# A change to a kernel

A Trainium2 kernel in raw Bass. Each change is traced through the code before it is run; then its result is given, and at the end why.

## The inputs

From the reference program:

~~~python
D_MODEL = 1024
BATCH = 1
SEQ = 512
DEPTH = 1
HEAD_DIM = 64
D_MIX = D_MODEL
N_HEADS_A = (D_MIX // 2) // HEAD_DIM
N_KV_A = 2
N_HEADS_B = (D_MIX // 2) // HEAD_DIM
DILATED_CONFIGS = ((128, 1), (512, 4), (2048, 16))
Q_BLOCK = 128
GRID_W = 64
ROPE_THETA = 10000.0
D_FF = 2816
EPS = 1e-6
NEG_INF = -1e30
A_Q = N_HEADS_A * HEAD_DIM
A_KV = N_KV_A * HEAD_DIM
B_QKV = N_HEADS_B * HEAD_DIM
QKV_COLS = A_Q + 2 * A_KV + 3 * B_QKV
QKV_SPLITS = (A_Q, A_Q + A_KV, A_Q + 2 * A_KV, A_Q + 2 * A_KV + B_QKV, A_Q + 2 * A_KV + 2 * B_QKV)
DEPTH_2 = 2
A_HEADS = 4
A_QK_DIM = 64
A_V_DIM = 2 * A_QK_DIM
A_QK_COLS = A_HEADS * 2 * A_QK_DIM
A_WIDTH = A_HEADS * A_V_DIM
ROPE_THETA_2 = 500000.0
ROPE_DIM = A_QK_DIM // 4
NEG_INF_2 = -1e30
C_WIDTH = 512
CONV_WIDTH = 3
R_HEADS = 4
R_QK_DIM = 64
R_V_DIM = 2 * R_QK_DIM
R_QK_COLS = R_HEADS * R_QK_DIM
R_WIDTH = R_HEADS * R_V_DIM
R_CHUNK = 128
RET_THETA = 10000.0
N_BRANCH = 3
BRANCH_WIDTH = 512
IN_COLS = sum(SPLIT_SIZES)
def setup_inputs(seed=0):
    out = dict(first_inputs(seed))
    for name, value in second_inputs(seed + 1).items():
        if name != "x":
            out[name + "_2"] = value
    return out
def setup_inputs(seed=0):
    import zlib
    import numpy as np
    out = dict(_drawn_inputs(seed))
    spreads = {}
    factors = {'ffn1_post_g': 3.504,
     'mix_post_g': 3.168,
     'q_norm_g': 6.005,
     'k_norm_g': 5.891,
     'ffn2_pre_g': 5.113,
     'ffn2_post_g': 6.965,
     'norm_g_2': 6.168,
     'attn_lambda_2': 2.84,
     'attn_subln_g_2': 200.0,
     'final_norm_g_2': 158.902}
    for name, (base, spread) in spreads.items():
        noise = np.random.default_rng([zlib.crc32(name.encode()), seed]).standard_normal(out[name].shape)
        drawn = base * np.exp(spread * noise) if base else spread * noise
        out[name] = __import__('jax').numpy.asarray(drawn.astype(out[name].dtype))
    for name, factor in factors.items():
        out[name] = (out[name] * factor).astype(out[name].dtype)
    return out
~~~

## The kernel

This version passes the check below. Parts that the changes do not touch are left out, as marked.

~~~python
import math
from contextlib import ExitStack
import numpy as np
import concourse.bass as bass
from concourse import mybir
ALU = mybir.AluOpType
ACT = mybir.ActivationFunctionType
AX = mybir.AxisListType
F32 = mybir.dt.float32
F32R = mybir.dt.float32r
BF16 = mybir.dt.bfloat16
P = 128
SEQ = 512
NC = SEQ // P
D = 1024
KD = D // P
FF = 2816
KF = FF // P
HD = 64
EPS = 1e-6
RING = 6
LEAD = 4
TAIL = 4
SLAB = 1024
# ... lines 25 to 34 left out
S_FFN = [0, N_IN + N_DOWN + N_QKV + N_OUT]
# ... lines 36 to 85 left out
def slab_slots():
    beside = {S_QKV: RING + 2, S_FFN[1]: RING, S_LAYER0: RING + 2, S_LAYER0 + N_LAYER: RING + 2}
    slot_of, turn_of, freed_by, users = [], [], [], [[] for _ in range(RING + 4)]
    for s in range(N_SLABS):
        first = next((b for b in beside if s in (b + 2, b + 3)), None)
# ... lines 91 to 101 left out
def build(nc, x, ffn1_pre_g, ffn1_post_g, ffn1_w_gate, ffn1_w_up, ffn1_w_down, mix_pre_g, mix_post_g,
# ... lines 103 to 105 left out
    with ExitStack() as ctx:
# ... lines 107 to 119 left out
        x_tok = put("x_tok", [NC, D])
# ... lines 121 to 126 left out
        raw_slots = [w_raw[:, i, :] for i in range(RING)]
        lo_slots = [w_lo[:, i, :] for i in range(RING)]
        hi_slots = [w_hi[:, i, :] for i in range(RING)]
        gains_at = place[0]
        g_pre = put("g_pre", [D])
# ... lines 132 to 139 left out
        xn = put("xn", [2, D])
# ... lines 141 to 145 left out
        def on(name, shape, kb, dtype=F32):
# ... lines 147 to 227 left out
        for i, off in enumerate((48, 64, 0, 8)):
            spot = area + 1024 * off
            raw_slots.append(at(f"x_raw{i}", [SLAB], F32, spot)[:, :])
            lo_slots.append(at(f"x_lo{i}", [SLAB], F32R, spot)[:, :])
            hi_slots.append(at(f"x_hi{i}", [SLAB], F32R, spot + 4 * SLAB)[:, :])
        bank = [ctx.enter_context(nc.psum_tensor(f"bank{i}", [P, SEQ], F32)) for i in range(8)]
        def f32(t):
            return t.bitcast(F32)
# ... lines 236 to 239 left out
        ss_x, root_x, inv_x = (col(123), col(124)), (col(125), col(126)), (col(5), col(6))
# ... lines 241 to 255 left out
            return col(114 + 2 * par + comp, n)
        sub_a = stat[:, 8:56]
        def sem(name):
            return ctx.enter_context(nc.semaphore(name))
# ... lines 260 to 265 stand in the diff
        tabs1_in, tabs2_in = sem("tabs1_in"), sem("tabs2_in")
        swap_in, swap_ready, count_in = sem("swap_in"), sem("swap_ready"), sem("count_in")
        decay_in = sem("decay_in")
        ident_ready = sem("ident_ready")
# ... lines 270 to 275 left out
        x_half, inv_ready, xn_half = sem("x_half"), sem("inv_ready"), sem("xn_half")
        rtx_done = sem("rtx_done")
        xn_ready = sem("xn_ready")
        tr_done = sem("tr_done")
        xth_done, xtl_done = sem("xth_done"), sem("xtl_done")
        tg_done = sem("tg_done")
        act_step, dve_step, pool_step = sem("act_step"), sem("dve_step"), sem("pool_step")
        out_done = sem("out_done")
# ... lines 284 to 318 left out
        slot_of, turn_of, freed_by = slab_slots()
# ... lines 320 to 356 left out
        def _(sp):
            def load(s, shape, src):
                if freed_by[s] > 0:
                    sp.wait_ge(w_used, freed_by[s])
                if s in (S_OUT1 + 4, S_OUT1 + 5):
                    sp.wait_ge(pv_done, STEPS // 2)
                dst = raw_slots[slot_of[s]][:, 0:shape[0] * shape[1]].rearrange("p (k n) -> p k n", k=shape[0])
                sp.dma_start(dst, src).then_inc(raw_in[slot_of[s]], 16)
            def gain(dst, src, done):
                sp.dma_start(dst[:, :], src.broadcast_to([P, D])).then_inc(done, 16)
# ... lines 367 to 386 left out
            def load_x(c):
                sp.dma_start(x_tok[:, c, :], x_v[:, c, :]).then_inc(x_in[c], 16)
# ... lines 389 to 391 left out
            def first_between(i):
                if i in (1, 2):
                    load_x(1 + i)
                if i == 5:
                    gain(g_post, ffn1_post_g, post_in)
                    sp.wait_ge(xn_ready, 4)
# ... lines 398 to 401 left out
            for g, (c0, width) in enumerate(QKV_GROUPS):
# ... lines 403 to 406 left out
                if g == 1:
                    sp.wait_ge(w_used, S_QKV)
                    sp.dma_start(rope1_sb[:, :, :], rope1).then_inc(tabs1_in, 16)
                    sp.dma_start(qk_gain[:, 0, :], q_norm_g.broadcast_to([P, HD])).then_inc(tabs1_in, 16)
                    sp.dma_start(qk_gain[:, 1, :], k_norm_g.broadcast_to([P, HD])).then_inc(tabs1_in, 16)
            for j in range(UNITS):
# ... lines 413 to 415 left out
                if j == 1:
                    sp.dma_start(swap_sb[:, :], swap).then_inc(swap_in, 16)
                    sp.dma_start(cos_t[:, :], rope_t[:, 0, :]).then_inc(swap_in, 16)
                    sp.dma_start(sin_t[:, :], rope_t[:, 1, :]).then_inc(swap_in, 16)
                    sp.dma_start(log_cnt[:, :, :], log_count).then_inc(count_in, 16)
            s = S_OUT1
            for half in range(2):
                for kp in range(KD // 2):
                    if s == S_OUT1 + 6:
                        sp.wait_ge(mx_done, 2 * STEPS)
# ... lines 426 to 429 left out
            def second_between(i):
                if i == 5:
                    sp.wait_ge(xn_ready, 12)
# ... lines 433 to 435 left out
            for l in range(LAYERS):
                s = layer_start(l)
                wi, wb = tiles(w_in_2[l]), w_branch_2[l]
                for g, c0 in enumerate((AQ, AK, AV, AZ, RQK, RZ, RV)):
# ... lines 440 to 445 left out
                    if g == 1:
                        sp.wait_ge(w_used, layer_start(l))
                        sp.wait_ge(xtl_done, 8 * (4 + l))
                        sp.dma_start(rope2_sb[:, :, :], rope2).then_inc(tabs2_in, 16)
                        sp.dma_start(tri_sb[:, :], tri).then_inc(tabs2_in, 16)
                        sp.dma_start(sub_g[:, :], attn_subln_g_2[l:l + 1, :].broadcast_to([P, P]))\
                            .then_inc(tabs2_in, 16)
                        sp.dma_start(lam_in[:, :], attn_lambda_2[l:l + 1].rearrange("o a b -> o (a b)")
                                     .broadcast_to([P, 4 * HD])).then_inc(tabs2_in, 16)
                        sp.dma_start(conv_w[:, :, :], conv_w_2[l]).then_inc(tabs2_in, 16)
                        sp.dma_start(decay_sb[:, :, :], decay).then_inc(decay_in, 16)
# ... lines 457 to 460 left out
                for jj in range(4):
                    for b in range(3):
                        for jh in range(2):
                            c0 = GATE + b * D + (2 * jj + jh) * P
# ... lines 465 to 468 left out
                    if jj == 0:
                        sp.wait_ge(r_a_done, 16 * (l + 1))
                        gain(g_pre, norm_g_2[1:2, :] if l == 0 else final_norm_g_2.rearrange("(o d) -> o d", o=1),
                             pre_in)
                out_loads(s, w_out_2[l])
            out_v = out.rearrange("o (c p) d -> p (o c) d", p=P)
            for c in range(NC):
                sp.wait_ge(xn_ready, 20 + c + 1)
                sl = slice(0, D) if c < NC - 1 else slice(512, D)
                sp.dma_start(out_v[:, c, sl], xn[:, c % 2, sl]).then_inc(out_done, 16)
                if c == 1:
                    sp.wait_ge(out_done, 32)
            sp.wait_ge(xn_half, 1)
            sp.dma_start(out_v[:, NC - 1, 0:512], xn[:, 1, 0:512]).then_inc(out_done, 16)
            sp.wait_ge(out_done, 16 * (NC + 1))
        @block.gpsimd
        def _(pool):
            pool.memset(ident[:, :], 0.0).then_inc(pool_step, 1)
            pool.wait_ge(pool_step, 1)
            pool.affine_select(out=ident[:, :], in_=ident[:, :], compare_op=ALU.not_equal, fill=1.0, base=0,
                               pattern=[[-1, P]], channel_multiplier=1).then_inc(ident_ready, 1)
            def lows(a, b):
                for s in range(a, b):
                    pool.wait_ge(hi_ready, s + 1)
                    i = slot_of[s]
                    pool.tensor_tensor(lo_slots[i], raw_slots[i], f32(hi_slots[i]), ALU.subtract).then_inc(lo_ready, 1)
# ... lines 495 to 500 left out
            def out_low(pair):
                hi, lo = head_out(pair)
                pool.wait_ge(ohi_done, pair + 1)
                pool.tensor_tensor(lo, o_sum[:, pair % 2, :], f32(hi), ALU.subtract).then_inc(olo_done, 1)
            def normalise(k):
                pool.wait_ge(rd_done, k + 1)
                for e in range(2):
                    p = probs_of(k)[:, e, :]
                    pool.tensor_scalar(p, p, inv_sum(k, e), 1.0, ALU.mult, ALU.mult).then_inc(pn_done, 1)
            def unit_sum(j):
                pool.wait_ge(us_done, j + 1)
                pool.tensor_tensor(u_sum[:, :], u_cos[j][:, :], u_sin[:, :], ALU.add)\
                    .then_inc(un_done, 1)
            def unit_low(j):
# ... lines 515 to 522 stand in the diff
                if k % 4 == 2 and k >= 6:
                    out_low((k - 6) // 4)
                if k % 3 == 2 and 0 <= k // 3 < UNITS:
                    unit_sum(k // 3)
                if k % 3 == 0 and 1 <= k // 3 <= UNITS:
                    unit_low(k // 3 - 1)
                if k % 3 == 1 and k > 0:
                    lows(done, slabs_cast(k))
                    done = slabs_cast(k)
            for l in range(LAYERS):
                upto = layer_start(l) + N_PROJ_A + LEAD
                lows(done, upto)
                for i in range(16):
# ... lines 536 to 539 left out
                    pool.tensor_scalar(p, p, factor2(n % 2), 1.0, ALU.mult, ALU.mult).then_inc(pw_done, 1)
                    lows(upto + i, upto + i + 1)
                done = upto + 16
                conv = layer_start(l) + N_PROJ_A + N_PROJ_B
                for h in range(4):
                    upto = conv + 16 + h + h // 2
                    lows(done, upto)
                    done = upto
                    pool.wait_ge(rqh_done, 4 * l + h + 1)
                    pool.tensor_tensor(sq_lo[:, :], r_sq[:, :], f32(sq_hi[:, :]), ALU.subtract).then_inc(rql_done, 1)
            lows(done, N_SLABS)
        @block.scalar
        def _(act):
# ... lines 553 to 557 left out
            cast = [0]
            def highs(upto):
                for s in range(cast[0], min(upto, N_SLABS)):
                    i = slot_of[s]
                    act.wait_ge(raw_in[i], 16 * (turn_of[s] + 1))
                    act.activation(hi_slots[i], raw_slots[i], ACT.Copy).then_inc(hi_ready, 1)
                    cast[0] = s + 1
            def norm_f(b, c):
# ... lines 566 to 570 left out
                link(act.activation(junk[:, 512:D], bank[c][:, :], ACT.Square, accum_out=ss_b))
                link(act.activation(ss_f, ss_b, ACT.Identity, bias=m * EPS, scale=m / D))
                act.activation(root_f[c % 2], ss_a, ACT.Sqrt, bias=ss_f, scale=m / D).then_inc(rtf_done, 1)
            def norm_x(b, c):
                if b == 0:
                    act.wait_ge(x_in[c], 16)
                else:
                    act.wait_ge(x_done, 4 * (b - 1) + c + 1)
                if c >= 2 or b >= 1:
# ... lines 580 to 587 stand in the diff
            def boundary(b):
                first = norm_f if b in (1, 2, 3) else (lambda b, c: None)
                s = stage_end(b)
                highs(s + 2)
                first(b, 0)
                if b == 2:
                    highs(s + 4)
# ... lines 595 to 597 left out
                    take_high(b, 0)
                    norm_f(b, 2)
                    take_high(b, 1)
# ... lines 601 to 603 left out
                    take_high(b, 2)
                    take_high(b, 3)
                    return
                norm_x(b, 0)
                highs(s + 4)
                if b == 5:
                    norm_x(b, 1)
                    act.wait_ge(x_half, 1)
                    link(act.activation(junk[:, 0:512], x_tok[:, 3, 0:512], ACT.Square, accum_out=ss_a))
                    act.activation(ss_f, ss_a, ACT.Identity, bias=EPS, scale=1.0 / D)
                    norm_x(b, 2)
                    act.wait_ge(x_done, 24 - 4)
                    act.wait_ge(xn_ready, 22)
                    link(act.activation(junk[:, 512:D], x_tok[:, 3, 512:D], ACT.Square, accum_out=ss_b))
                    act.activation(root_x[1], ss_b, ACT.Sqrt, bias=ss_f, scale=1.0 / D).then_inc(rtx_done, 1)
                    act.wait_ge(inv_ready, 1)
                    act.activation(xn[:, 1, 0:512], xn[:, 1, 0:512], ACT.Copy, scale=inv_x[1]).then_inc(xn_half, 1)
                    return
                for c in range(NC):
                    if c + 1 < NC:
                        first(b, c + 1)
                    if b < 5:
                        take_high(b, c)
                    if c + 1 < NC:
                        norm_x(b, c + 1)
            def ffn(n):
                s0, f0 = S_FFN[n], KF * n
                def hidden_high(f):
                    act.wait_ge(h_done, f0 + 1 + f)
                    act.activation(h_hi[:, f, :], h_raw[:, f % 2, :], ACT.Copy).then_inc(hhi_done, 1)
                for f in range(KF):
                    act.wait_ge(w_used, s0 + 2 * f + 1)
# ... lines 636 to 639 left out
                    highs(s0 + 2 * f + LEAD + 1)
                    if f >= 1:
                        hidden_high(f - 1)
                    highs(s0 + 2 * f + LEAD + 2)
                hidden_high(KF - 1)
                highs(s0 + N_IN + N_DOWN)
            act.wait_ge(ident_ready, 1)
# ... lines 647 to 655 stand in the diff
            norm_x(0, 3)
            take_high(0, 2)
            take_high(0, 3)
            ffn(0)
            boundary(1)
            s = S_QKV
            highs(s + 6)
            for c in range(NC):
# ... lines 664 to 670 left out
                act.activation(qa_tok[:, c, :], bank[c][:, :], ACT.Copy).then_inc(qsq_done, 1)
                highs(s + 6 + min(c, 2))
                act.wait_ge(qss_done, c + 1)
                act.activation(q_root[:, 8 * c:8 * c + 8], q_ss[:, 8 * c:8 * c + 8], ACT.Sqrt, bias=EPS, scale=1.0 / HD)\
                    .then_inc(qrt_done, 1)
            def take_turned(u):
                src, (hi, _), is_q = unit(u)
                act.wait_ge(qt_done, u + 1)
                act.activation(hi, src[:, :], ACT.Copy, scale=0.125 if is_q else 1.0).then_inc(qkh_done, 1)
            for c in range(NC):
# ... lines 681 to 684 left out
                act.activation(kv_tok[:, c, :], bank[4 + c][:, 0:256], ACT.Copy).then_inc(kv_evac, 1)
            act.wait_ge(kv_evac, NC)
            act.activation(k_sq[:, :, :], kv_tok[:, :, 0:P], ACT.Square).then_inc(ksq_done, 1)
            highs(s + 9)
            act.activation(va_hilo[:, :, :, 0:HD], kv_tok[:, :, P:2 * P].rearrange("p c (h d) -> p c h d", h=2),
                           ACT.Copy).then_inc(vhi_done, 1)
            act.wait_ge(kss_done, 1)
            act.activation(k_root, k_ss, ACT.Sqrt, bias=EPS, scale=1.0 / HD).then_inc(krt_done, 1)
            act.wait_ge(swap_in, 48)
            act.activation(swap_r[:, :], swap_sb[:, :], ACT.Copy).then_inc(swap_ready, 1)
# ... lines 695 to 700 left out
            for c in range(NC):
# ... lines 702 to 705 left out
                act.activation(vb_hilo[c // 2][:, c % 2, :, 0:HD], bank[c][:, :].rearrange("p (h d) -> p h d", h=8),
                               ACT.Copy).then_inc(vhi_done, 1)
# ... lines 708 to 723 left out
            def unit_raw(j):
# ... lines 725 to 727 left out
                act.activation(u_hi[:, :], bank[0][:, :], ACT.Copy).then_inc(uh_done, 1)
            def unit_high(j):
                act.wait_ge(un_done, j + 1)
                act.activation(unit_home(j)[:, 0, :], u_sum[:, :], ACT.Copy).then_inc(unh_done, 1)
            def low_rows(v):
# ... lines 733 to 735 left out
                act.activation(o_low[0:HD, :], bank[7][HD:P, :], ACT.Copy).then_inc(olow_done, 1)
            def out_high(pair):
                act.wait_ge(osum_done, 2 * pair + 2)
                act.activation(head_out(pair)[0], o_sum[:, pair % 2, :], ACT.Copy).then_inc(ohi_done, 1)
# ... lines 740 to 760 left out
            for l in range(LAYERS):
# ... lines 762 to 765 left out
                def evacuate(g, dst):
                    for c in range(NC):
                        wait_group_chunk(act, l, g, c)
                        act.activation(dst(c), bank[4 * (g == 1) + c][:, :], ACT.Copy).then_inc(pj_evac, 1)
                def pair_high(t):
# ... lines 771 to 774 left out
                    act.activation(k_hi, kb, ACT.Copy).then_inc(t2h_done, 1)
                highs(s + 6)
                for c in range(NC):
# ... lines 778 to 781 left out
                    act.activation(qk2[:, c, 0:512], bank[c][:, :], ACT.Copy).then_inc(pj_evac, 1)
# ... lines 783 to 805 left out
                for i in range(18):
# ... lines 807 to 820 left out
                    if i == 16:
                        act.wait_ge(w_used, conv + 1)
                        act.activation(cc_sb[:, :], bank[4][:, :], ACT.Copy).then_inc(cc_done, 1)
                    if 1 <= i <= 16:
# ... lines 825 to 827 left out
                        act.activation(pt2_hi[:, m % 2, 0:w], bank[6][:, 0:w], ACT.Copy).then_inc(p2h_done, 1)
# ... lines 829 to 838 left out
                def root(sub):
                    act.activation(sub[:, 16:32], sub[:, 0:16], ACT.Sqrt, bias=EPS, scale=1.0 / P).then_inc(sub_rt, 1)
                def branch_high(c):
                    act.wait_ge(bt_done, 4 * l + c + 1)
                    act.activation(ba_hi[:, :, cols(c)], bank[4][:, :].rearrange("p (k n) -> p k n", k=4),
                                   ACT.Copy).then_inc(bth_done, 1)
                def retained_high(h):
                    act.wait_ge(br_ready, 8 * l + 4 + h + 1)
                    act.activation(br_hi[:, h, :], r_out[:, h, :], ACT.Copy).then_inc(bth_done, 1)
                def out_squares(h):
# ... lines 849 to 853 left out
                    act.activation(sq_hi[:, :], r_sq[:, :], ACT.Copy).then_inc(rqh_done, 1)
# ... lines 855 to 864 left out
                for i in range(16):
# ... lines 866 to 873 left out
                    act.activation(pt2_hi[:, n % 2, 0:w], ret_a[:, n % 2, 0:w], ACT.Copy).then_inc(r_h_done, 1)
# ... lines 875 to 878 left out
                    if i < 15 and kind == 0:
                        act.wait_ge(w_used, conv + i + 2)
                        act.wait_ge(u_done, 4 * l + t)
                        act.activation(cc_sb[:, :], bank[4][:, :], ACT.Copy).then_inc(cc_done, 1)
                    if kind == 0:
                        act.wait_ge(y_done, 4 * l + t)
                        act.activation(c_hi[:, t - 1, :], y_sb[:, :], ACT.Copy).then_inc(ch_done, 1)
# ... lines 886 to 904 left out
                for nn in range(12):
# ... lines 906 to 913 left out
                    if nn % 3 == 2:
                        for jh in range(2):
                            k = 2 * (nn // 3) + jh
                            act.wait_ge(ms_done, 8 * l + k + 1)
                            act.activation(m_hi(k), m_sum[:, jh, :], ACT.Copy).then_inc(mh_done, 1)
# ... lines 919 to 921 left out
        def _(dve):
# ... lines 923 to 927 left out
            def scaled(b, c):
# ... lines 929 to 933 left out
                for half, bk in enumerate((bank[4 + c], bank[c])):
                    sl = cols(half, 512)
                    ins = dve.scalar_tensor_tensor(out=xn[:, c % 2, sl], in0=bk[:, :], scalar=inv_f[c % 2],
                                                   in1=g_post[:, sl], op0=ALU.mult, op1=ALU.mult)
                link(ins)
            def added(c):
                dve.tensor_tensor(x_tok[:, c, :], x_tok[:, c, :], xn[:, c % 2, :], ALU.add).then_inc(x_done, 1)
            def new_x(b, c):
# ... lines 942 to 944 left out
                elif b >= 4:
                    wait_chunk_sums(dve, b, c)
                    for half, bk in enumerate((bank[4 + c], bank[c])):
                        sl = cols(half, 512)
                        ins = dve.tensor_tensor(x_tok[:, c, sl], bk[:, :], x_tok[:, c, sl], ALU.add)
                    ins.then_inc(x_done, 1)
            def normed(b, c):
                dve.wait_ge(rtx_done, 4 * b + c + 1)
                link(dve.reciprocal(inv_x[c % 2], root_x[c % 2]))
                if c == 0:
                    dve.wait_ge(pre_in, 16 * (b + 1))
                if b in (0, 4) and c >= 2:
# ... lines 957 to 966 stand in the diff
                                            f32(xt_hi[:, ks, cols(c)]), ALU.subtract).then_inc(xtl_done, 1)
            def boundary(b):
                if b == 2:
                    new_x(b, 0)
# ... lines 971 to 973 left out
                    take_low(b, 0)
                    scaled(b, 2)
                    take_low(b, 1)
# ... lines 977 to 980 left out
                    take_low(b, 2)
                    take_low(b, 3)
# ... lines 983 to 985 left out
                if b == 5:
# ... lines 987 to 989 left out
                    dve.tensor_tensor(x_tok[:, 3, 0:512], bank[7][:, :], x_tok[:, 3, 0:512], ALU.add).then_inc(x_half, 1)
# ... lines 991 to 993 left out
                    dve.tensor_tensor(xn[:, 1, 0:512], x_tok[:, 3, 0:512], g_pre[:, 0:512], ALU.mult)
                    wait_chunk_sums(dve, b, 3)
                    dve.tensor_tensor(x_tok[:, 3, 512:D], bank[3][:, :], x_tok[:, 3, 512:D], ALU.add).then_inc(x_done, 1)
                    dve.wait_ge(rtx_done, 24)
                    dve.reciprocal(inv_x[1], root_x[1]).then_inc(inv_ready, 1)
                    dve.wait_ge(inv_ready, 1)
                    dve.scalar_tensor_tensor(out=xn[:, 1, 512:D], in0=x_tok[:, 3, 512:D], scalar=inv_x[1],
                                             in1=g_pre[:, 512:D], op0=ALU.mult, op1=ALU.mult).then_inc(xn_ready, 1)
                    return
                for c in range(NC):
                    if c + 1 < NC:
                        new_x(b, c + 1)
                    if b < 5:
                        take_low(b, c)
                    if c + 1 < NC:
                        normed(b, c + 1)
            def ffn(n):
                s0, f0 = S_FFN[n], KF * n
                def hidden_low(f):
                    dve.wait_ge(hhi_done, f0 + 1 + f)
                    dve.tensor_tensor(h_lo[:, f, :], h_raw[:, f % 2, :], f32(h_hi[:, f, :]), ALU.subtract)\
                        .then_inc(hlo_done, 1)
                for f in range(KF):
                    dve.wait_ge(w_used, s0 + 2 * f + 2)
# ... lines 1018 to 1021 left out
                    dve.tensor_tensor(h_raw[:, f % 2, :], bank[gate_up_banks(f)[1]][:, :], act_gate[:, f % 2, :],
                                      ALU.mult).then_inc(h_done, 1)
                    if f >= 1:
                        hidden_low(f - 1)
                hidden_low(KF - 1)
# ... lines 1027 to 1032 stand in the diff
            boundary(1)
            def rotate(src, dst, blocks, half, cos, sin, heads, tmp_cos=t_cos, tmp_sin=t_sin):
                n = heads * blocks * 2 * half
                tc = tmp_cos[:, 0:n].rearrange("p (h d) -> p h d", h=heads)
                dve.tensor_tensor(tc, src, cos.unsqueeze(1).to_broadcast([P, heads, blocks * 2 * half]), ALU.mult)
# ... lines 1038 to 1040 left out
                for t in range(2):
                    ins = dve.tensor_tensor(ts[:, :, :, t, :], xs[:, :, :, 1 - t, :],
                                            sn[:, :, t, :].unsqueeze(1).to_broadcast([P, heads, blocks, half]),
                                            ALU.mult)
# ... lines 1045 to 1053 left out
            def normal_rope(c, src, n, inv, tab, tok, dsts):
                link(dve.tensor_tensor(tok, src, inv.unsqueeze(2).to_broadcast([P, n, HD]), ALU.mult))
                return rotate(tok, dsts, 2, 16, axial[:, tab, 0, c, :], axial[:, tab, 1, c, :], n)
            for c in range(NC):
                dve.wait_ge(qsq_done, c + 1)
                square_sums(q_sq[:, c % 2, :], 8, q_ss[:, 8 * c:8 * c + 8]).then_inc(qss_done, 1)
                if c == 0:
                    dve.wait_ge(tabs1_in, 48)
                    for i in range(2):
                        cos, sin = rope1_sb[:, :, 0:HD], rope1_sb[:, :, HD:2 * HD]
                        dve.tensor_tensor(axial[:, i, 0, :, :], cos,
                                          qk_gain[:, i, :].unsqueeze(1).to_broadcast([P, NC, HD]), ALU.mult)
# ... lines 1066 to 1089 left out
            dve.tensor_tensor(va_hilo[:, :, :, HD:P], kv_tok[:, :, P:2 * P].rearrange("p c (h d) -> p c h d", h=2),
                              f32(va_hilo[:, :, :, 0:HD]), ALU.subtract).then_inc(vlo_done, 1)
# ... lines 1092 to 1101 left out
            for c in range(NC):
                dve.wait_ge(vhi_done, c + 2)
                v = vb_hilo[c // 2][:, c % 2, :, :]
                dve.tensor_tensor(v[:, :, HD:P], bank[c][:, :].rearrange("p (h d) -> p h d", h=8),
                                  f32(v[:, :, 0:HD]), ALU.subtract).then_inc(vlo_done, 1)
            def row_maximum(k, e):
# ... lines 1108 to 1119 left out
                if e == 1:
                    link(ins)
                    dve.tensor_scalar(neg_max(k, 0, 2), row_max(k, 0, 2), -1.0, None, ALU.mult).then_inc(mx_done, 2)
# ... lines 1123 to 1125 left out
            def probs_low(k, e):
                v, j = divmod(k, 2)
                dve.wait_ge(pth_done, 2 * k + e + 1)
                dve.tensor_tensor(pt_lo[:, v % 2, e, :, cols(j)],
                                  turned_t_bank(e)[:, :].rearrange("p (j q) -> p j q", j=NC),
                                  f32(pt_hi[:, v % 2, e, :, cols(j)]), ALU.subtract).then_inc(ptl_done, 1)
            def unit_cos(j):
# ... lines 1133 to 1136 left out
                dve.tensor_tensor(u_cos[j][:, :], bank[0][:, :], cos_t[:, :], ALU.mult).then_inc(uc_done, 1)
            def unit_sin(j):
                dve.wait_ge(ur_done, j + 1)
                dve.tensor_tensor(u_sin[:, :], bank[0][:, :], sin_t[:, :], ALU.mult).then_inc(us_done, 1)
# ... lines 1141 to 1169 left out
            for l in range(LAYERS):
# ... lines 1171 to 1197 left out
                def pair_low2(t):
# ... lines 1199 to 1202 left out
                    dve.tensor_tensor(k_lo, kb, f32(k_hi), ALU.subtract).then_inc(t2l_done, 1)
                def value_low(hi, lo, first):
                    for c in range(NC):
                        dve.wait_ge(pj_evac, first + c + 1)
                        dve.tensor_tensor(lo[:, c, :], bank[c][:, :], f32(hi[:, c, :]), ALU.subtract)\
                            .then_inc(v2lo_done, 1)
                def map_maxima(i):
# ... lines 1210 to 1221 left out
                    dve.tensor_scalar(neg_max2(par, 0, 2), max2, -1.0, None, ALU.mult).then_inc(nm2_done, 1)
# ... lines 1223 to 1225 left out
                for c in range(NC):
                    dve.wait_ge(pj_evac, pj + 8 + c + 1)
                    dve.tensor_tensor(va_pair[:, c, :, P:2 * P], bank[c][:, :].rearrange("p (h d) -> p h d", h=4),
                                      f32(va_pair[:, c, :, 0:P]), ALU.subtract).then_inc(v2lo_done, 1)
# ... lines 1230 to 1236 left out
                for i in range(17):
# ... lines 1238 to 1240 left out
                    if i < 16:
# ... lines 1242 to 1247 left out
                        dve.tensor_tensor(factor2(par, 1), factor2(par, 1), neg_lam, ALU.mult).then_inc(c2_done, 1)
# ... lines 1249 to 1256 left out
                        dve.scalar_tensor_tensor(out=p2[:, 2 * par, 0:w], in0=p2[:, 2 * par + 1, 0:w],
                                                 scalar=factor2(par, 1), in1=p2[:, 2 * par, 0:w],
                                                 op0=ALU.mult, op1=ALU.add).then_inc(w2_done, 1)
                        if i == 15:
                            value_low(vr_hi, vr_lo, pj + 24)
                    if i >= 1:
# ... lines 1263 to 1265 left out
                        dve.tensor_tensor(pt2_lo[:, m % 2, 0:w], bank[6][:, 0:w], f32(pt2_hi[:, m % 2, 0:w]),
                                          ALU.subtract).then_inc(p2l_done, 1)
# ... lines 1268 to 1272 left out
                def branch_low(c):
                    dve.wait_ge(bth_done, 8 * l + c + 1)
                    dve.tensor_tensor(ba_lo[:, :, cols(c)], bank[4][:, :].rearrange("p (k n) -> p k n", k=4),
                                      f32(ba_hi[:, :, cols(c)]), ALU.subtract).then_inc(btl_done, 1)
# ... lines 1277 to 1280 left out
                def normed_out(h):
# ... lines 1282 to 1284 left out
                    dve.tensor_tensor(r_out[:, h, :], r_out[:, h, :], rz[:, h, :], ALU.mult).then_inc(br_ready, 1)
# ... lines 1286 to 1294 left out
                for i in range(16):
# ... lines 1296 to 1307 left out
                    if kind == 1:
                        dve.wait_ge(cc_done, 4 * l + t + 1)
                        dve.wait_ge(w_used, layer_start(l) + N_PROJ_A + N_PROJ_B + i + 2)
                        dve.tensor_tensor(u_sb[:, 2:SEQ + 2], bank[5][:, :], cc_sb[:, :], ALU.mult).then_inc(u_done, 1)
# ... lines 1312 to 1320 left out
                    if kind == 3:
                        dve.wait_ge(w_used, layer_start(l) + N_PROJ_A + N_PROJ_B + i + 2)
                        dve.tensor_tensor(y_sb[:, :], bank[5][:, :], y_sb[:, :], ALU.mult).then_inc(yb_done, 1)
                        dve.wait_ge(yb_done, 4 * l + t + 1)
                        dve.wait_ge(cz_done, 4 * l + t + 1)
                        dve.tensor_tensor(y_sb[:, :], y_sb[:, :], cz_sb[:, :], ALU.mult).then_inc(y_done, 1)
# ... lines 1327 to 1331 left out
                    dve.tensor_tensor(pt2_lo[:, n % 2, 0:w], ret_a[:, n % 2, 0:w], f32(pt2_hi[:, n % 2, 0:w]),
                                      ALU.subtract).then_inc(r_l_done, 1)
# ... lines 1334 to 1340 left out
                    if 4 <= i < 8:
                        c = i - 4
                        dve.wait_ge(z_done, 8 * l + c + 1)
                        dve.tensor_tensor(o2[:, c, :], o2[:, c, :], az[:, c, :], ALU.mult).then_inc(br_ready, 1)
# ... lines 1345 to 1348 left out
                for nn in range(12):
# ... lines 1350 to 1359 left out
                    for jh in range(2):
                        dve.wait_ge(gs_done, 2 * n + jh + 1)
                        src, g = bank[b4 + 2 + jh][:, :], gate_sb[:, jh, :]
                        if b == 0:
# ... lines 1364 to 1366 left out
                            dve.tensor_tensor(m_sum[:, jh, :], src, g, ALU.mult).then_inc(gm_done, 1)
                        else:
                            dve.tensor_tensor(m_tmp[:, :], src, g, ALU.mult).then_inc(gm_done, 1)
# ... lines 1370 to 1376 left out
                    if b == 2:
                        for jh in range(2):
                            k = 2 * jj + jh
                            dve.wait_ge(mh_done, 8 * l + k + 1)
                            dve.tensor_tensor(m_lo(k), m_sum[:, jh, :], f32(m_hi(k)), ALU.subtract)\
# ... lines 1382 to 1384 left out
        def _(pe):
            def transposes(dst, src):
                for k, blk in enumerate(src):
                    ins = pe.matmul(dst[:, cols(k)], blk, ident[:, :], is_transpose=True)
                return ins
            def three(out_ap, a, b, first, last):
                (ah, al), (bh, bl) = a, b
                pe.matmul(out_ap, ah, bh, start=first, stop=False)
# ... lines 1393 to 1399 stand in the diff
                             for w in (hi_slots[i], lo_slots[i]))
            def x_part(k, c=None):
                sl = slice(0, SEQ) if c is None else cols(c)
                return xt_hi[:, k, sl], xt_lo[:, k, sl]
            def feature_tile(s, dst):
                ready(s)
# ... lines 1406 to 1408 left out
            def half_tile(s, dst, half):
                if half == 0:
                    ready(s)
# ... lines 1412 to 1415 left out
            def token_group(s, banks, width=512):
                nk = 2 * 512 // width
                for k0 in range(0, KD, nk):
                    ready(s)
# ... lines 1420 to 1426 left out
            def chunk_group(s, b):
                for c in range(NC):
                    for q in range(4):
                        if q in (0, 2):
                            pe.wait_ge(xtl_done, 2 * (4 * b + c) + q // 2 + 1)
                        if c == 0:
                            ready(s + q)
# ... lines 1434 to 1437 left out
                            ins.then_inc(w_used, 1)
                    if c < NC - 1:
                        ins.then_inc(tg_done, 1)
                    if c < 2:
# ... lines 1442 to 1449 stand in the diff
                    banks = bank[4:8] if half == 0 else bank[0:4]
                    for kp in range(n_k // 2):
                        if half == 1 and kp == n_k // 2 - TAIL:
                            break
                        if half == 0:
                            part_ready(2 * kp + 2)
                        ready(s)
                        for k in range(2):
                            for c in range(NC):
                                if half == 0 and made(kp, c):
                                    continue
# ... lines 1461 to 1466 left out
                for c in range(NC):
                    for q in range(TAIL):
                        kp = n_k // 2 - TAIL + q
                        if c == 0:
                            ready(s + q)
# ... lines 1472 to 1478 left out
                    if c < NC - 1:
                        ins.then_inc(acc_done, 1)
                    if b < 5 and c >= 2 and b != 2:
                        turn_chunk(b, c - 2)
# ... lines 1483 to 1495 stand in the diff
                        if half == 1:
                            ins.then_inc(w_used, 1)
                        elif q in (1, 2):
                            turn_chunk(b, 1 + q)
                for f in range(2, KF):
# ... lines 1501 to 1503 left out
                    elif f > 3:
                        pe.wait_ge(silu_done, f0 + f - 1)
                    feature_tile(s0 + 2 * f, bank[gate][:, :])
                    if f > 3:
                        pe.wait_ge(h_done, f0 + f - 1)
                    feature_tile(s0 + 2 * f + 1, bank[up][:, :])
# ... lines 1510 to 1514 left out
                out_product(s0 + N_IN, 1 + 2 * n, KF, lambda k, c: (h_hi[:, k, cols(c)], h_lo[:, k, cols(c)]),
                            hidden_ready)
            def keep_busy(n):
                for _ in range(n):
                    pe.matmul(bank[7][:, 0:P], ident[:, :], ident[:, :], is_transpose=True)
            pe.wait_ge(ident_ready, 1)
            keep_busy(36)
# ... lines 1522 to 1528 stand in the diff
            for q in range(2):
                ready(s + 4 + q)
                for c in range(NC):
                    for k in range(4):
# ... lines 1533 to 1536 left out
                    elif q == 1:
# ... lines 1538 to 1540 left out
            def value_slab(q):
                ready(s + 6 + q)
                for c in range(NC):
# ... lines 1544 to 1550 left out
                    elif q == 3:
# ... lines 1552 to 1875 left out
~~~

## The check

Each version is built for the chip and then run in the instruction-level simulator with its race detector on. The run must end, and the outputs must be finite and agree with the reference within bounds. A version can fail by a data race, a semaphore race, a deadlock, NaN or inf, wrong values, a read of memory that it has not written, or a refusal by the build. The simulator fills memory that was never written with NaN and refuses most reads of bytes that still belong to an earlier tile.

## Change 1, to the kernel above

~~~diff
--- before.py
+++ after.py
@@ -260,6 +260,7 @@
         raw_in = [sem(f"raw_in{i}") for i in range(RING + 4)]
         hi_ready = sem("hi_ready")
         lo_ready = sem("lo_ready")
+        first_hi, first_lo, second_lo, xn_first = sem("first_hi"), sem("first_lo"), sem("second_lo"), sem("xn_first")
         w_used = sem("w_used")
         x_in = [sem(f"x_in{c}") for c in range(NC)]
         pre_in, post_in = sem("pre_in"), sem("post_in")
@@ -515,8 +516,14 @@
                 pool.wait_ge(unh_done, j + 1)
                 hi, lo = unit_home(j)[:, 0, :], unit_home(j)[:, 1, :]
                 pool.tensor_tensor(lo, u_sum[:, :], f32(hi), ALU.subtract).then_inc(unl_done, 1)
+            pool.wait_ge(first_hi, 1)
+            pool.tensor_tensor(lo_slots[0][:, 0:512], raw_slots[0][:, 0:512], f32(hi_slots[0][:, 0:512]),
+                               ALU.subtract).then_inc(first_lo, 1)
+            pool.wait_ge(hi_ready, 1)
+            pool.tensor_tensor(lo_slots[0][:, 512:SLAB], raw_slots[0][:, 512:SLAB], f32(hi_slots[0][:, 512:SLAB]),
+                               ALU.subtract).then_inc(lo_ready, 1)
             done = slabs_cast(-2)
-            lows(0, done)
+            lows(2, done)
             for k in range(-1, STEPS + 3):
                 if k + 1 < STEPS:
                     normalise(k + 1)
@@ -580,8 +587,9 @@
                     act.wait_ge(xn_ready, 4 * b + c - 1)
                 link(act.activation(junk[:, :], x_tok[:, c, :], ACT.Square, accum_out=ss_x[c % 2]))
                 act.activation(root_x[c % 2], ss_x[c % 2], ACT.Sqrt, bias=EPS, scale=1.0 / D).then_inc(rtx_done, 1)
-            def take_high(b, c):
-                for half, bk in enumerate((bank[c], bank[4 + c])):
+            def take_high(b, c, halves=(0, 1)):
+                for half in halves:
+                    bk = bank[4 * half + c]
                     act.wait_ge(tr_done, 2 * (4 * b + c) + half + 1)
                     act.activation(xt_hi[:, 4 * half:4 * half + 4, cols(c)],
                                          bk[:, :].rearrange("p (k n) -> p k n", k=4), ACT.Copy).then_inc(xth_done, 1)
@@ -647,9 +655,13 @@
             act.activation(root_x[0], ident[:, 0:1], ACT.Sqrt)
             norm_x(0, 0)
             norm_x(0, 1)
-            highs(1)
             take_high(0, 0)
-            take_high(0, 1)
+            act.wait_ge(raw_in[slot_of[0]], 16)
+            act.activation(hi_slots[0][:, 0:512], raw_slots[0][:, 0:512], ACT.Copy).then_inc(first_hi, 1)
+            take_high(0, 1, (0,))
+            act.activation(hi_slots[0][:, 512:SLAB], raw_slots[0][:, 512:SLAB], ACT.Copy).then_inc(hi_ready, 1)
+            cast[0] = 1
+            take_high(0, 1, (1,))
             highs(3)
             norm_x(0, 2)
             highs(4)
@@ -957,10 +969,17 @@
                     dve.wait_ge(tr_done, 2 * (4 * b + c - 1))
                 if b == 5 and c >= 2:
                     dve.wait_ge(out_done, 32)
+                if b == 0 and c == 1:
+                    dve.scalar_tensor_tensor(out=xn[:, 1, 0:512], in0=x_tok[:, 1, 0:512], scalar=inv_x[1],
+                                             in1=g_pre[:, 0:512], op0=ALU.mult, op1=ALU.mult).then_inc(xn_first, 1)
+                    dve.scalar_tensor_tensor(out=xn[:, 1, 512:D], in0=x_tok[:, 1, 512:D], scalar=inv_x[1],
+                                             in1=g_pre[:, 512:D], op0=ALU.mult, op1=ALU.mult).then_inc(xn_ready, 1)
+                    return
                 dve.scalar_tensor_tensor(out=xn[:, c % 2, :], in0=x_tok[:, c, :], scalar=inv_x[c % 2], in1=g_pre[:, :],
                                          op0=ALU.mult, op1=ALU.mult).then_inc(xn_ready, 1)
-            def take_low(b, c):
-                for half, bk in enumerate((bank[c], bank[4 + c])):
+            def take_low(b, c, halves=(0, 1)):
+                for half in halves:
+                    bk = bank[4 * half + c]
                     dve.wait_ge(xth_done, 2 * (4 * b + c) + half + 1)
                     ks = slice(4 * half, 4 * half + 4)
                     dve.tensor_tensor(xt_lo[:, ks, cols(c)], bk[:, :].rearrange("p (k n) -> p k n", k=4),
@@ -1027,6 +1046,15 @@
             for h in (0, 2):
                 normed(0, h)
                 normed(0, h + 1)
+                if h == 0:
+                    take_low(0, 0, (0,))
+                    take_low(0, 1, (0,))
+                    take_low(0, 0, (1,))
+                    take_low(0, 1, (1,))
+                    dve.wait_ge(hi_ready, 2)
+                    i = slot_of[1]
+                    dve.tensor_tensor(lo_slots[i], raw_slots[i], f32(hi_slots[i]), ALU.subtract).then_inc(second_lo, 1)
+                    continue
                 take_low(0, h)
                 take_low(0, h + 1)
             ffn(0)
@@ -1393,7 +1421,10 @@
                 pe.matmul(out_ap, ah, bl, start=False, stop=False)
                 return pe.matmul(out_ap, al, bh, start=False, stop=last)
             def ready(s):
-                pe.wait_ge(lo_ready, s + 1)
+                if s == 1:
+                    pe.wait_ge(second_lo, 1)
+                else:
+                    pe.wait_ge(lo_ready, max(s, 1))
             def slab(s, k, n, width):
                 i = slot_of[s]
                 return tuple(w[:, 0:n * width].rearrange("p (k n) -> p k n", k=n)[:, k, :]
@@ -1442,8 +1473,11 @@
                         turn_chunk(b, c + 2)
                 return s + 4
             def turn_chunk(b, c):
-                pe.wait_ge(xn_ready, 4 * b + c + 1)
                 for half, bk in enumerate((bank[c], bank[4 + c])):
+                    if half == 0 and (b, c) == (0, 1):
+                        pe.wait_ge(xn_first, 1)
+                    else:
+                        pe.wait_ge(xn_ready, 4 * b + c + 1)
                     transposes(bk, [xn[:, c % 2, cols(4 * half + k)] for k in range(4)]).then_inc(tr_done, 1)
             def out_product(s, b, n_k, part, part_ready, made=lambda kp, c: False):
                 for half in range(2):
@@ -1483,13 +1517,18 @@
             def ffn(n):
                 s0, f0, b = S_FFN[n], KF * n, 2 * n
                 for half in range(2):
-                    pe.wait_ge(xtl_done, 2 * (4 * b + 2 * half + 2) - 1)
+                    first = (b, half) == (0, 0)
+                    pe.wait_ge(xtl_done, 2 if first else 2 * (4 * b + 2 * half + 2) - 1)
                     for q in range(4):
                         dst = bank[gate_up_banks(q // 2)[q % 2]]
-                        if half == 0:
+                        if first and q == 0:
+                            pe.wait_ge(first_lo, 1)
+                        elif half == 0:
                             ready(s0 + q)
                         for k in range(KD):
                             if q == 0 and k == KD // 2:
+                                if first:
+                                    ready(s0)
                                 pe.wait_ge(xtl_done, 2 * (4 * b + 2 * half + 2))
                             xh, xl = (v[:, cols(half, 256)] for v in x_part(k))
                             ins = three(dst[:, cols(half, 256)], slab(s0 + q, k, KD, P), (xh, xl), k == 0, k == KD - 1)
@@ -1522,7 +1561,7 @@
             turn_chunk(0, 0)
             keep_busy(6)
             turn_chunk(0, 1)
-            keep_busy(8)
+            keep_busy(6)
             ffn(0)
             s = S_QKV
             chunk_group(s, 1)
~~~

### Trace

1. Hunks in order.
   - New semaphores first_hi, first_lo, second_lo, xn_first.
   - Pool: slab 0's low part is made in two halves (first_lo, then lo_ready). `lows(0, done)` becomes `lows(2, done)`.
   - ACT: `take_high` gains `halves`, with bank `4 * half + c`.
   - ACT start: slab 0's cast is split (first_hi, hi_ready) around the chunk 1 reads, and `cast[0] = 1`.
   - DVE: `normed(0, 1)` is written as two halves of xn[:, 1]; `take_low` gains `halves`.
   - DVE start: low order is (c0,h0), (c1,h0), (c0,h1), (c1,h1), then slab 1's low part (second_lo).
   - PE: `ready` is remapped, `turn_chunk(0, 1)` waits per half, `ffn` starts at xtl_done 2 and first_lo, and the last `keep_busy` drops from 8 to 6.

2. lo_ready counts. Pool gives 1 after slab 0's second half, then slab 2 gives 2, and slab s gives s. PE's `ready(s)` waits `max(s, 1)`: slab 0 wants 1, slab 2 wants 2, slab 3 wants 3, the last wants N_SLABS-1. Slab 1 waits `second_lo`. Does a later Pool call restart at 0 or 1? `done` is still `slabs_cast(-2)` and moves on from there, so each slab from 2 up is made once. Only Pool increments lo_ready. The counts match. No printed wait on lo_ready exists outside `ready`.

3. hi_ready counts. ACT gives 1 at slab 0's second half. `cast[0] = 1` makes `highs(3)` start at slab 1, giving 2 and 3. Pool's slab 2 waits hi_ready 3, and DVE's slab 1 waits 2. Both fit. ACT waits `raw_in[slot_of[0]]` before both halves of slab 0. The code names slot 0 literally. The lines that set slot_of[0] are left out; a ring of six beginning at slab 0 makes 0 the natural value, though this is not printed.

4. Slab 0 halves on PE. For q = 0, k = 0..3, `slab(0, k, 8, 128)` reads columns 0..511 of hi and lo. first_lo follows Pool's half, which followed first_hi, so both are written. At k = 4 `ready(s0)` waits lo_ready 1, and columns 512..1023 of lo follow Pool's wait on hi_ready 1. k = 7 ends at column 1023. Both halves are covered. q = 1 passes `ready(1)`. In half 1, `first` is False and no slab wait is needed, since the same queue has waited already.

5. xtl_done order. DVE increments: 1 = (c0,h0), 2 = (c1,h0), 3 = (c0,h1), 4 = (c1,h1). PE needs xt features k = 0..3, tokens 0..255, which is exactly count 2. At k = 4 it waits 2*(0+0+2) = 4, all of chunks 0 and 1. Half 1 waits 7: chunk 2 gives 5 and 6, chunk 3's first half gives 7; at k = 4 it waits 8. For n = 1 the formula is the old one. The DVE side waits xth_done 1, 3, 2, 4, while ACT produces (c0,h0), (c0,h1), (c1,h0), (c1,h1) as 1, 2, 3, 4, so each read of a bank comes after ACT's read of it.

6. Can PE's earlier start overwrite a PSUM bank still being read? At xtl_done 2, banks 0 and 1 have been read by both engines. Bank 4 has been read by ACT (xth 3 comes after xth 2) but DVE may still be reading it as (c0,h1), and bank 5 is still busy. Formerly the wait of 3 freed 0, 4 and 1. The first write goes to `bank[gate_up_banks(0)[0]]`. Were that bank 4, there would be a race and a collision. Chunks 2 and 3 are transposed into 2, 6, 3, 7 between q = 1 and half 1, so the four destinations must be 0, 1, 4, 5. The definition of `gate_up_banks` is left out. With bank 0 or 1 first, q = 0 is safe. The other q begin after xtl_done 4, when all four are free. This point stays open, with bank 0 the likelier choice for the first index.

7. xn halves. `xn_first` covers columns 0..511, and PE's first four transposes read blocks 0..3, just those. The second half waits xn_ready 2 (chunk 0 gave 1, chunk 1's second half gives 2). inv_x[1] is read after `link(dve.reciprocal(...))`, and g_pre after chunk 0's pre_in wait on the same queue. DVE's rewrite of xn[:, 0] for chunk 2 waits tr_done 2, and chunk 3's of xn[:, 1] waits tr_done 4, both after their transposes. This holds.

8. Does DVE's wait for hi_ready 2 close a cycle? It needs ACT through `take_high(0, 1, (1,))` (tr_done 4), then slab 1's raw load. PE reaches tr_done 4 with xn_ready 2, already given. ACT's `norm_x(0, 2)` comes after `highs(3)` and asks xn_ready 1. DVE then does `normed(0, 2)`; PE's q = 1 waits second_lo, issued before it, and then `turn_chunk(0, 2)` waits xn_ready 3. ACT's `norm_x(0, 3)` waits xn_ready 2. Pool's slabs 2 and 3 need highs(3) and highs(4), the latter ahead of any wait on chunk 2's transposes. The graph runs forward without a loop.

9. Slot reuse for slab 1. DVE now reads raw and hi and writes lo of its slot. The next load there waits w_used, raised by PE's half 1 matmul on slab 1, which comes after `ready(1)` and so after second_lo. ACT's next hi write follows raw_in, and Pool's next lo write follows hi_ready. The chain covers all three buffers. Raw bytes are visible to DVE through ACT's raw_in wait, then hi_ready 2.

10. Operands. DVE subtract into an F32R SBUF slot matches Pool's old form in shape: 1024 columns, two SBUF inputs both starting at partition 0, so the quadrant hazard in the Trainium skill's VectorE page does not arise. `keep_busy` writes bank 7 only, in PE order before chunk 3's transposes; six instead of eight changes timing only. Four more semaphores go against the 256 on the core, of which some are reserved; the total cannot be formed from the printed lines, but the visible names stay under it.

11. Weighing. Every count, half and chain in the printed lines closes. The riskiest new access is PE's first gate matmul at xtl_done 2, closed by `pe.wait_ge(xtl_done, 2 if first else ...)` provided the first gate bank is 0 or 1; a race on bank 4 is the remaining way to fail. A pass is expected.

Verdict before the run: it passes the check (chance of passing: 80 in 100).

### Result

The version passed the check.

## Why change 1 passed

A near version failed with a data race:

~~~text
RaceCondition: Single-core race (core 0)
READ(xn_61) without proper synchronization with prior op WRITE(xn_61) which is Activation instruction #1189, but this READ is only synchronized with Activation instructions through #1188. The current op is SDMA packets on HWDGE queue of SP (qSPDynamicHW) engines 0,1,2,3,4,5,6,7,8,9,10,11,12,13,14,15 (#370 on engine 0).
Prior Instruction I-4399 : ACT Activation wait:S[inv_ready]>=1 out=[dt.float32@xn_61_set+1024:[[2048, 128], [1, 512]]] in=[dt.float32@xn_61_set+1024:[[2048, 128], [1, 512]], 0, dt.float32@stat_64_set+6:[[176, 128], [1, 1]], 0] func=ActivationFunctionType.Copy  update:S[xn_first]++1
[cut]
~~~

From that version to this one:

~~~diff
--- before.py
+++ after.py
@@ -480,5 +480,5 @@
                 if c == 1:
                     sp.wait_ge(out_done, 32)
-            sp.wait_ge(xn_first, 1)
+            sp.wait_ge(xn_half, 1)
             sp.dma_start(out_v[:, NC - 1, 0:512], xn[:, 1, 0:512]).then_inc(out_done, 16)
             sp.wait_ge(out_done, 16 * (NC + 1))
@@ -626,5 +626,5 @@
                     act.activation(root_x[1], ss_b, ACT.Sqrt, bias=ss_f, scale=1.0 / D).then_inc(rtx_done, 1)
                     act.wait_ge(inv_ready, 1)
-                    act.activation(xn[:, 1, 0:512], xn[:, 1, 0:512], ACT.Copy, scale=inv_x[1]).then_inc(xn_first, 1)
+                    act.activation(xn[:, 1, 0:512], xn[:, 1, 0:512], ACT.Copy, scale=inv_x[1]).then_inc(xn_half, 1)
                     return
                 for c in range(NC):
~~~

The change adds a semaphore, `xn_first`, for the first half of `xn[:, 1, :]`, columns 0 to 511, in `normed(0, 1)`, and the kernel already has one, `xn_half`, for the same columns at the very end. While each of the two is waited for at 1, they must stay separate. Here DVE's first half does `.then_inc(xn_first, 1)` and only PE's `turn_chunk(0, 1)` waits on it, while the last ACT scale does `.then_inc(xn_half, 1)` and SP does `sp.wait_ge(xn_half, 1)` before the `dma_start` of `xn[:, 1, 0:512]`.

In the near version both events raised `xn_first`. DVE had already brought it to 1 at the start, so SP's `wait_ge(xn_first, 1)` was met long before ACT's scaling. The message names that pair: the ACT instruction with `update:S[xn_first]++1` writes xn, and the SP queue's DMA reads it, synchronized with Activation only through #1188 and not #1189. The rule, from the code and message: a wait for 1 proves only the first increment.

The slab counts hold too: Pool gives `lo_ready` 1 for slab 0 and s for each slab s from 2, matching `max(s, 1)`, and slab 1 has `second_lo`.

On a chip. No chip run of this version is shown, and a pass in the simulator leaves that open.

The trace in hindsight. The forecast was right. Steps 2, 4, 5 and 7 decided it by counting lo_ready, the slab halves, xtl_done and the xn halves. Step 7 followed `xn_first` to PE but never set it beside `xn_half`, the risk the near version exposes. Steps 3 and 6 leaned on left-out lines: the value of slot_of[0] and `gate_up_banks`. The pass rules out a race on bank 4 in the simulated program; it does not print the bank order. Step 10's semaphore total was an estimate, and the build accepted it.

To carry over. When a change adds an early partial signal for a buffer that already has a later one, check that each wait's semaphore is raised only by the event meant, or that the wait's value counts the earlier increments too, since a wait for 1 is satisfied by whichever increment comes first.
